# A change to a kernel

A Trainium2 kernel in raw Bass. Each change is traced through the code before it is run; then its result is given, and at the end why.

## The inputs

From the reference program:

~~~python
D_MODEL = 1024
BATCH = 1
SEQ = 256
DEPTH = 2
N_MEM = 256
ATT_GROUPS = ((128, 1), (512, 4), (2048, 16))
N_ATT_GROUPS = len(ATT_GROUPS)
ATT_HEADS = 4
ATT_HEAD_DIM = 128
ATT_WIDTH = ATT_HEADS * ATT_HEAD_DIM
Q_BLOCK = 128
HGRN_EXPAND = 128
HGRN_WIDTH = D_MODEL
HGRN_HEADS = HGRN_WIDTH // HGRN_EXPAND
HGRN_CHUNK = 64
D_FF = 2816
X_HEADS = 4
X_HEAD_DIM = D_MODEL // X_HEADS
ROPE_THETA = 10000.0
EPS = 1e-6
IN_SIZES = (N_ATT_GROUPS * ATT_WIDTH,) * 3 + (HGRN_WIDTH,) * 4 + (D_MODEL,) * 2
N_IN = sum(IN_SIZES)
HEAD_DIM = 64
D_MIX = D_MODEL
N_HEADS_A = 4
N_HEADS_B = 4
N_HEADS_C = D_MIX // HEAD_DIM - N_HEADS_A - N_HEADS_B
ROPE_DIM = HEAD_DIM // 4
ROPE_THETA_2 = 500000.0
MOBA_BLOCK = 256
MOBA_TOPK = 3
DSA_TOPK = 256
IDX_HEADS = 8
IDX_DIM = 64
N_MOD = 9
RMS_EPS = 1e-6
NEG = -1e30
D_IN = sum(SPLIT_SIZES)
_drawn_inputs = setup_inputs
def setup_inputs(seed=0):
    out = dict(first_inputs(seed))
    for name, value in second_inputs(seed + 1).items():
        if name != "x":
            out[name + "_2"] = value
    return out
def setup_inputs(seed=0):
    import zlib
    import numpy as np
    out = dict(_drawn_inputs(seed))
    spreads = {}
    factors = {'ffn1_norm': 3.086,
     'hgrn_head_norm': 4.608,
     'xattn_norm': 8.0,
     'mem_norm': 7.478,
     'ffn2_norm': 3.87,
     'qk_g_2': 8.0,
     'out_g_2': 4.01}
    for name, (base, spread) in spreads.items():
        noise = np.random.default_rng([zlib.crc32(name.encode()), seed]).standard_normal(out[name].shape)
        drawn = base * np.exp(spread * noise) if base else spread * noise
        out[name] = __import__('jax').numpy.asarray(drawn.astype(out[name].dtype))
    for name, factor in factors.items():
        out[name] = (out[name] * factor).astype(out[name].dtype)
    return out
~~~

## The kernel

This version passes the check below. Parts that the changes do not touch are left out, as marked.

~~~python
from contextlib import ExitStack
import numpy as np
import concourse.bass as bass
from concourse import mybir
F32 = mybir.dt.float32
F32R = mybir.dt.float32r
BF16 = mybir.dt.bfloat16
I32 = mybir.dt.int32
U8 = mybir.dt.uint8
ACT = mybir.ActivationFunctionType
ALU = mybir.AluOpType
AX = mybir.AxisListType
P = 128
T = 256
D = 1024
KD = D // P
DEPTH = 2
D_FF = 2816
CHUNKS = D_FF // T
EPS = 1e-6
GROUPS = ((128, 1), (512, 4), (2048, 16))
NG = len(GROUPS)
HEADS = 4
DH = 128
# ... lines 25 to 30 left out
TILE = 2048
FFN_TILES = 3 * CHUNKS
TWO_PI = 2 * np.pi
FFN_A = 0
MIX = FFN_A + FFN_TILES
# ... lines 36 to 42 left out
X_Q = M_KV1 + 6
X_O = X_Q + 4
FFN_B = X_O + 4
TILES_1 = FFN_B + FFN_TILES
HD = 64
HA, HB, HC = 4, 4, 8
# ... lines 49 to 68 stand in the diff
USES_2 = [(TILES_2 - j + RING - 1) // RING for j in range(RING)]
V1_FFN1, V1_MIX, V1_HEAD, V1_X, V1_MEM, V1_FFN2 = (KD * i for i in range(6))
V1_W = 6 * KD
V2_NORM, V2_OUT, V2_QK, V2_ADA = 0, 3 * KD, 4 * KD, 4 * KD + 4
V2_W = V2_ADA + 72
VEC_1 = 0
VEC_2 = VEC_1 + DEPTH * V1_W
VEC_LB = VEC_2 + DEPTH * V2_W
VEC_FIN = VEC_LB + DEPTH * KD
VEC_C = VEC_FIN + KD
VEC_INV = VEC_C + KD
VEC_W = VEC_INV + 1
# ... lines 81 to 90 left out
RUN = 64
class Chain:
    def __init__(self, eng, sem):
        self.eng, self.sem, self.n = eng, sem, 0
    def __call__(self, ins):
# ... lines 96 to 102 stand in the diff
        def sem(name):
            return ctx.enter_context(nc.semaphore(name))
        ring = sb("ring", [P, RING, TILE])
        x = sb("x", [P, KD, T])
        h = sb("h", [P, KD, T])
        mem = sb("mem", [P, KD, T])
        ffn_x_at = nc.sbuf_base
        qk = sb("qk", [P, 24, T])
        val = sb("val", [P, 2, NG * HEADS * DH])
        ffn_w_at = nc.sbuf_base
        hq = sb("hq", [P, KD, T])
        hk = sb("hk", [P, KD, T])
        hb = sb("hb", [P, KD, T])
        hi = sb("hi", [P, 2, D])
        a_hg = sb("a_hg", [P, HG, 3, P])
        att = sb("att", [P, HEADS, T])
        assert nc.sbuf_base - ffn_w_at == SPLITS * 2 * TILE * 4
        w_hi = nc.alloc_sbuf_tensor_at("w_hi", [P, SPLITS, TILE], F32R, offset=ffn_w_at)
        w_lo = nc.alloc_sbuf_tensor_at("w_lo", [P, SPLITS, TILE], F32R, offset=ffn_w_at + SPLITS * TILE * 4)
# ... lines 122 to 125 left out
        e_buf = [sb("e0", [P, KD, T]), sb("e1", [P, KD, T])]
        prob = [sb("prob0", [P, 9 * P]), sb("prob1", [P, 9 * P])]
        prob_t = sb("prob_t", [P, NG, 3 * P])
        con_sb = sb("con_sb", [P, C_W])
        vec_sb = sb("vec_sb", [P, VEC_W])
        lm = sb("lm", [P, LEVELS, P], U8)
        cos1 = sb("cos1", [P, T])
        sin1 = sb("sin1", [P, T])
        rope_a = sb("rope_a", [P, 2, T])
        rope_b = sb("rope_b", [P, 2, T])
# ... lines 136 to 142 stand in the diff
        small2 = sb("small2", [P, 2 * IDX])
        one = sb("one", [P, 1])
        eps = sb("eps", [P, 1])
        silu_c = sb("silu_c", [P, KD])
# ... lines 147 to 152 stand in the diff
        ident, ones = C(C_ID, P), C(C_ONE, P)
        loaded = [sem(f"slot_loaded{j}") for j in range(RING)]
        first = sem("tile_done")
        s = {"tile_done": first}
        for name in (
            "dve_chain", "act_chain", "pool_chain", "w_hi_ready", "w_lo_ready", "silu_done", "hidden_step", "prod_done", "x_ready", "sq_ready",
            "ss_ready", "var_ready", "rstd_ready", "h_ready", "evac_done", "forget_exp", "forget_ready", "log_ready",
            "cumsum_ready", "decay_arg", "decay_exp", "e_ready", "level_done", "level_used", "a_zeroed", "rot_done",
# ... lines 161 to 167 stand in the diff
            s[name] = sem(name)
        nums = [v.num for v in s.values()]
        layer_sems = range(min(nums), max(nums) + 1)
        S = type("S", (), s)
        def slot_wait(pe, l, block, p, m=0):
            j = p % RING
            if block == 1:
                before = l * (16 * USES_1[j]) + 16 * (p // RING + 1)
            else:
                before = l * (16 * USES_2[j]) + 16 * (DEPTH * USES_1[j] + p // RING + 1)
            pe.wait_ge(loaded[j], before + m * 16 if not isinstance(m, int) else before)
        def block_w(p, k, n):
            return ring[:, p % RING, k * T + n * P:k * T + (n + 1) * P]
        def project(pe, l, block, p, bank, src, m=0, start=True):
            slot_wait(pe, l, block, p, m)
            for n in range(2):
                for k in range(KD):
                    mm = nc.tensor.matmul(ps[:, bank, n * T:(n + 1) * T], block_w(p, k, n), src[:, k, :],
                                          start=(k == 0), stop=(k == KD - 1))
            mm.then_inc(S.tile_done, 1)
        def project_tok(pe, l, block, p, bank, src):
            slot_wait(pe, l, block, p)
# ... lines 190 to 194 left out
            mm.then_inc(S.tile_done, 1)
        def stream_in(sp, l, tiles, base, last_layer):
            full = tiles // RING
            with sp.Fori(1, full) as g:
                for j in range(RING):
                    sp.wait_ge(S.tile_done, g * RING + (j - RING + 1))
                    sp.dma_start(ring[:, j, :], tile_at(g * RING + l * tiles + (base + j))).then_inc(loaded[j], 16)
            for p in range(full * RING, tiles):
                sp.wait_ge(S.tile_done, p - RING + 1)
                sp.dma_start(ring[:, p % RING, :], tile_at(l * tiles + (base + p))).then_inc(loaded[p % RING], 16)
            def ahead(l):
                for j in range(RING):
                    last = (tiles - 1 - j) // RING * RING + j
                    sp.wait_ge(S.tile_done, last + 1)
                    sp.dma_start(ring[:, j, :], tile_at(l * tiles + (base + tiles + j))).then_inc(loaded[j], 16)
# ... lines 210 to 217 left out
        def norm_act(act, chain, n, x_count, sq, src=x, between=None):
            for half in range(2):
                if x_count:
                    act.wait_ge(S.x_ready, x_count)
# ... lines 222 to 228 left out
        def norm_pe(pe, n, sq):
# ... lines 230 to 233 left out
            mm.then_inc(S.ss_ready, 1)
# ... lines 235 to 238 left out
        def rstd_dve(dve, chain, n):
            dve.wait_ge(S.ss_ready, n + 1)
            nc.vector.tensor_scalar(var[:], ps[:, 0, 0:T], 1.0 / D, EPS, ALU.mult, ALU.add).then_inc(S.var_ready, 1)
            dve.wait_ge(S.rstd_ready, n + 1)
            refine(chain, rstd[:], var[:])
        def norm_dve(dve, chain, n, x_count, gain, shift=None, src=x, dst=h, split=False, stats=True, between=None):
            if x_count:
                dve.wait_ge(S.x_ready, x_count)
            for k in range(KD):
                ins = nc.vector.tensor_scalar(dst[:, k, :], src[:, k, :], gain[:, k:k + 1], None, ALU.mult)
            chain(ins)
            if between:
                between()
            if stats:
                rstd_dve(dve, chain, n)
            for half in range(2):
                part = dst[:, 4 * half:4 * half + 4, :]
                ins = nc.vector.tensor_tensor(part, part, rstd[:].unsqueeze(1).broadcast_to([P, 4, T]), ALU.mult)
                if shift is not None:
                    chain(ins)
                    for k in range(4 * half, 4 * half + 4):
                        ins = nc.vector.tensor_scalar(dst[:, k, :], dst[:, k, :], shift[:, k:k + 1], None, ALU.add)
                if split:
                    chain(ins)
                    hi_, lo = (b[:, 4 * half:4 * half + 4, :] for b in (h_hi, h_lo))
                    chain(nc.vector.tensor_copy(hi_, part))
                    ins = nc.vector.tensor_tensor(lo, part, hi_.bitcast(F32), ALU.subtract)
                ins.then_inc(S.h_ready, 1)
        def triple(out, hi_w, lo_w, hi_x, lo_x, start, stop, group=False):
# ... lines 268 to 271 left out
        def ffn_pe(pe, p0, f, n):
            def split_wait(t, m):
                pe.wait_ge(S.w_lo_ready, count(f, t, m))
            def gate_up(i, t, bank, m, inputs=None):
                for which, done in ((0, S.silu_done), (1, S.prod_done)):
                    pe.wait_ge(done, i + (CHUNKS * f + 1))
# ... lines 278 to 286 left out
                    mm.then_inc(S.tile_done, 1)
            def down(i, t, buf, m):
                pe.wait_ge(S.prod_done, i + (CHUNKS * f + 3))
                split_wait(t, m)
                for k in range(2):
                    for d in range(KD):
                        w = slice(k * D + d * P, k * D + (d + 1) * P)
# ... lines 294 to 296 left out
                mm.then_inc(S.tile_done, 1)
            for b in range(4):
                nc.tensor.matmul(ps[:, 4 + b, :], zeros[:, 0:P], zeros[:], start=True, stop=True)
            pe.wait_ge(S.h_ready, 2 * n + 1)
            gate_up(0, 0, 0, 0, inputs=2 * n + 2)
            with pe.Fori(0, CHUNKS // 2) as m:
                for b in range(2):
                    t = 2 + 3 * b
# ... lines 305 to 310 stand in the diff
        def done(p0, t, m):
            return p0 + t + 1 if isinstance(m, int) else m * RING + (p0 + t + 1)
        def first_high(act, l, block, p0, tiles=range(SPLITS)):
            for t in tiles:
                slot_wait(act, l, block, p0 + t)
                nc.scalar.activation(w_hi[:, t, :], ring[:, (p0 + t) % RING, :], ACT.Copy).then_inc(S.w_hi_ready, 1)
        def ffn_act(act, l, block, p0, f):
            def split(t, m):
                if isinstance(m, int) and t >= FFN_TILES:
                    return
                act.wait_ge(S.tile_done, done(p0, t - SPLITS, m))
                slot_wait(act, l, block, p0 + t, m)
                nc.scalar.activation(w_hi[:, t % SPLITS, :], ring[:, (p0 + t) % RING, :],
                                     ACT.Copy).then_inc(S.w_hi_ready, 1)
            def silu(t, b, m):
                act.wait_ge(S.tile_done, done(p0, t, m))
                nc.scalar.activation(g_buf[b], ps[:, b, :], ACT.Silu).then_inc(S.silu_done, 1)
# ... lines 328 to 351 left out
        def ffn_dve(dve, p0, f, split_before):
            def split(t, m):
                low_split(dve, p0, f, t, m)
            def gated(i, t, b, m):
                dve.wait_ge(S.silu_done, i + (CHUNKS * f + 3))
                dve.wait_ge(S.tile_done, done(p0, t, m))
# ... lines 358 to 383 left out
        def residual(dve, p_last, bank, scale):
            for b in range(4):
                dve.wait_ge(S.tile_done, p_last(b) + 1)
                if isinstance(scale, float):
                    part = x[:, 2 * b:2 * b + 2, :].rearrange("p k t -> p (k t)")
                    nc.vector.scalar_tensor_tensor(out=part, in0=ps[:, bank + b, :], scalar=scale, in1=part,
                                                   op0=ALU.mult, op1=ALU.add).then_inc(S.x_ready, 1)
                else:
# ... lines 392 to 395 left out
                    ins.then_inc(S.x_ready, 1)
        with nc.Block() as block:
            @block.sync
            def _(sp):
                sp.dma_start(con_sb[:], con[:, 0:C_W]).then_inc(S.load, 16)
                sp.dma_start(vec_sb[:], vec).then_inc(S.load, 16)
                sp.dma_start(pos_i[:], pos.broadcast_to([P, T])).then_inc(S.load, 16)
                sp.dma_start(e_buf[1][:].rearrange("p k t -> p (k t)")[:, 0:LEVELS * P], lmask).then_inc(S.load, 16)
                sp.dma_start(mem[:], mem_t.rearrange("(k p) t -> p k t", p=P)).then_inc(S.load, 16)
                sp.dma_start(x[:], x_t.rearrange("(k p) t -> p k t", p=P)).then_inc(S.load, 16)
                for j in range(RING):
                    sp.dma_start(ring[:, j, :], stream[j]).then_inc(loaded[j], 16)
                sp.wait_ge(S.load, 96)
            @block.gpsimd
            def _(pool):
                nc.gpsimd.memset(zeros[:], 0.0)
# ... lines 412 to 417 left out
            def _(act):
                chain = Chain(act, S.act_chain)
                act.wait_ge(S.load, 96)
                act.wait_ge(S.vec_ready, 1)
                norm_act(act, chain, 0, 0, e_buf[0], mem)
                act.wait_ge(S.decay_arg, 1)
                nc.scalar.activation(lb[:], lb[:], ACT.Exp).then_inc(S.decay_exp, 1)
# ... lines 425 to 430 stand in the diff
                dve.wait_ge(S.load, 96)
                nc.vector.tensor_copy(lm[:].rearrange("p a b -> p (a b)"),
                                      e_buf[1][:].rearrange("p k t -> p (k t)")[:, 0:LEVELS * P])
                rstd_dve(dve, chain, 0)
                nc.vector.tensor_tensor(mem[:], mem[:], rstd[:].unsqueeze(1).broadcast_to([P, KD, T]), ALU.mult)
                lbv = vec_sb[:, VEC_LB:VEC_LB + DEPTH * KD].rearrange("p (l k) -> p l k", l=DEPTH)
                top = small[:, 0:KD]
                chain(nc.vector.tensor_tensor(top, lbv[:, 0, :], lbv[:, 1, :], ALU.max))
                nc.vector.tensor_tensor(lb[:], lbv, top.unsqueeze(1).broadcast_to([P, DEPTH, KD]),
                                        ALU.subtract).then_inc(S.decay_arg, 1)
                dve.wait_ge(S.decay_exp, 1)
                chain(nc.vector.tensor_tensor(top, lb[:, 0, :], lb[:, 1, :], ALU.add))
                chain(nc.vector.reciprocal(top, top))
                chain(nc.vector.tensor_tensor(lb[:], lb[:], top.unsqueeze(1).broadcast_to([P, DEPTH, KD]), ALU.mult))
                chain(nc.vector.tensor_tensor(lb[:, 1, :], lb[:, 0, :], lb[:, 1, :], ALU.add))
# ... lines 446 to 454 left out
                for table, quarter in ((sin1, 0.0), (cos1, 0.25)):
# ... lines 456 to 458 left out
                    chain(nc.vector.scalar_tensor_tensor(out=table[:], in0=turn, scalar=-c1, in1=ang,
                                                         op0=ALU.mult, op1=ALU.add))
                    for c in (c2, c3):
                        chain(nc.vector.scalar_tensor_tensor(out=table[:], in0=turn, scalar=-c, in1=table[:],
                                                             op0=ALU.mult, op1=ALU.add))
                    chain(nc.vector.tensor_scalar(table[:], table[:], quarter * TWO_PI, None, ALU.add))
                    pi = float(np.nextafter(np.float32(np.pi), np.float32(0)))
# ... lines 466 to 473 left out
            v = buf[:].rearrange("p k (g two c) -> p (k g) two c", two=2, c=half)
            return v[:, :, 0, :], v[:, :, 1, :]
# ... lines 476 to 483 stand in the diff
                if n >= 3:
                    pe.wait_ge(S.evac_done, n - 2)
# ... lines 486 to 590 left out
            pe.wait_ge(S.o_ready, 1)
# ... lines 592 to 600 left out
            for j in range(2):
                p = M_YA + j
                slot_wait(pe, l, 1, p)
# ... lines 604 to 608 left out
                mm.then_inc(S.tile_done, 1)
# ... lines 610 to 622 left out
            pe.wait_ge(S.x_ready, 8)
# ... lines 624 to 649 left out
            def x_weigh(hd):
                pe.wait_ge(S.pt_ready, HEADS + hd + 1)
                pt = prob_t[:].rearrange("p a b -> p (a b)")
                for dt in range(2):
                    for kt in range(2):
                        c = hd * XHD + dt * P
                        mm = nc.tensor.matmul(ps[:, hd, dt * T:(dt + 1) * T], val[:, kt, c:c + P],
# ... lines 657 to 666 left out
            pe.wait_ge(S.att_ready, 2 * HEADS)
            for b in range(4):
                project(pe, l, 1, X_O + b, 4 + b, e_buf[1])
# ... lines 670 to 681 stand in the diff
                src = ps[:, bank, :]
                if len(out.shape) == 3:
                    src = src.rearrange("p (a t) -> p a t", a=2)
                nc.scalar.activation(out, src, func, scale=scale).then_inc(S.evac_done, 1)
# ... lines 686 to 696 left out
            for i in range(LEVELS + 1):
                for n in (2 * i, 2 * i + 1):
                    dst = qk[:, 2 * n:2 * n + 2, :] if n < 12 else val[:, :, (n - 12) * T:(n - 11) * T]
# ... lines 700 to 790 left out
        def one_dve(dve, l):
            chain = Chain(dve, S.dve_chain)
            dve.sem_inc(S.prod_done, 2)
            chain(nc.vector.tensor_copy(v_now[:, 0:V1_W], vec_sb[:, bass.ds(l * V1_W + VEC_1, V1_W)]))
            chain(nc.vector.tensor_copy(lb_now[:, 1, :], lb[:].rearrange("p l k -> p (l k)")[:, bass.ds(l * KD, KD)]))
            nc.vector.tensor_scalar(lb_now[:, 0, :], lb_now[:, 1, :], -1.0, 1.0, ALU.mult, ALU.add)
            nc.vector.memset(small[:, 15:16], 0.0).then_inc(S.vec_ready, 1)
            norm_dve(dve, chain, 0, 0, v_now[:, V1_FFN1:V1_FFN1 + KD], split=True,
                     between=lambda: first_low(dve, FFN_A, 0, (0,)))
# ... lines 800 to 805 stand in the diff
            for hd in range(HG):
                ins = nc.vector.tensor_scalar(hk[:, hd, :], hk[:, hd, :], lb_now[:, 0, hd:hd + 1],
                                              lb_now[:, 1, hd:hd + 1], ALU.mult, ALU.add)
            chain(ins)
            nc.vector.tensor_scalar(hb[:], hk[:], 2.0 ** -64, None, ALU.max).then_inc(S.forget_ready, 1)
            chain(nc.vector.tensor_scalar(hk[:], hk[:], -1.0, 1.0, ALU.mult, ALU.add))
# ... lines 812 to 815 left out
            nc.vector.tensor_tensor_scan(b_flat, keep, b_flat, 0.0, ALU.mult, ALU.add).then_inc(S.cumsum_ready, 1)
            dve.wait_ge(S.cumsum_ready, 1)
            def args(i):
# ... lines 819 to 825 left out
                if half == 2 * RUN:
                    e = e_buf[i % 2][:].rearrange("p k (c n) -> p k c n", n=RUN)
                    b = hb[:].rearrange("p k (c n) -> p k c n", n=RUN)
                    end = [b[:, :, c, RUN - 1:RUN].broadcast_to([P, KD, RUN]) for c in range(3)]
# ... lines 830 to 833 left out
                    nc.vector.tensor_tensor(e[:, :, 0, :], e[:, :, 0, :], end[1], ALU.add).then_inc(S.decay_arg, 1)
# ... lines 835 to 849 left out
            def gather(i):
                if i == 0:
                    dve.wait_ge(S.a_zeroed, 1)
                for g in range(2):
# ... lines 854 to 857 left out
                    else:
                        src = ps[:, 4 + 2 * g:6 + 2 * g, :].rearrange("p b (a two t) -> p (b a) two t", a=2, two=2)
# ... lines 860 to 884 left out
            nc.vector.tensor_scalar(hq_flat, ps[:, 4:8, :].rearrange("p b t -> p (b t)"), 1.0 / P, EPS,
                                    ALU.mult, ALU.add).then_inc(S.o_var, 1)
# ... lines 887 to 895 left out
            ins.then_inc(S.o_ready, 1)
# ... lines 897 to 926 left out
            for hd in range(HEADS):
                parts = ((ps[:, 4, 0:3 * P], 0, 3 * P),
# ... lines 929 to 934 left out
            for b in range(4):
                dve.wait_ge(S.tile_done, M_YB + b + 1)
                part = e_buf[0][:, 2 * b:2 * b + 2, :].rearrange("p k t -> p (k t)")
                nc.vector.scalar_tensor_tensor(out=part, in0=part, scalar=1.0, in1=ps[:, 4 + b, :],
                                               op0=ALU.add, op1=ALU.mult).then_inc(S.yb_used, 1)
            dve.wait_ge(S.yb_used, 4)
            for j in range(2):
                dve.wait_ge(S.tile_done, M_YA + j + 1)
                part = e_buf[1][:, 4 * j:4 * j + 4, :].rearrange("p k t -> p (k t)")
                nc.vector.scalar_tensor_tensor(out=part, in0=part, scalar=1.0,
                                               in1=ps[:, 2 * j:2 * j + 2, :].rearrange("p b t -> p (b t)"),
                                               op0=ALU.add, op1=ALU.mult).then_inc(S.ya_used, 1)
                dve.wait_ge(S.ya_used, j + 1)
                nc.vector.tensor_tensor(part, part, e_buf[0][:, 4 * j:4 * j + 4, :].rearrange("p k t -> p (k t)"),
                                        ALU.add).then_inc(S.merged, 1)
            residual(dve, lambda b: M_OUT + b, 0, 0.5)
            norm_dve(dve, chain, 2, 8, v_now[:, V1_X:V1_X + KD])
# ... lines 952 to 963 left out
            first_low(dve, FFN_B, 1, range(SPLITS))
            residual(dve, lambda b: X_O + b, 4, 1.0)
# ... lines 966 to 972 stand in the diff
                part = qk[:, 2 * n:2 * n + 2, :]
                pool.wait_ge(S.evac_done, 12 + n + 1)
                if n >= 1:
                    pool.wait_ge(S.rope_done, n)
                nc.gpsimd.tensor_tensor(rope_a[:], part, cos1[:].unsqueeze(1).broadcast_to([P, 2, T]),
# ... lines 978 to 980 left out
                nc.gpsimd.tensor_tensor(part, rope_a[:], rope_b[:], ALU.add).then_inc(S.rope_done, 1)
            pool.wait_ge(S.scores_done, HEADS)
            pool.wait_ge(S.vec_ready, 1)
            for k in range(KD):
# ... lines 985 to 990 stand in the diff
                def _(sp):
                    stream_in(sp, l, TILES_1, 0, False)
# ... lines 993 to 1005 left out
        with nc.Block() as block:
            @block.sync
            def _(sp):
                sp.dma_start(con_sb[:, C_OWN:C_W], con[:, C_OWN + C_NEXT:C_W + C_NEXT]).then_inc(S.load, 16)
                sp.wait_ge(S.load, 16)
            @block.tensor
            def _(pe):
# ... lines 1013 to 1019 stand in the diff
                rstd_dve(dve, Chain(dve, S.dve_chain), 0)
                for k in range(KD):
                    nc.vector.scalar_tensor_tensor(out=x[:, k, :], in0=x[:, k, :],
                                                   scalar=vec_sb[:, VEC_FIN + k:VEC_FIN + k + 1], in1=rstd[:],
# ... lines 1024 to 1032 left out
        m8 = hb[:].rearrange("p k t -> p (k t)")[:, 6 * P:6 * P + 16]
        relu = e_buf[0][:].rearrange("p k t -> p (k t)").rearrange("p (u n) -> p u n", u=4)
        st = a_hg[:].rearrange("p a b c -> p (a b c)").rearrange("p (u n) -> p u n", u=8)
# ... lines 1036 to 1060 stand in the diff
            def tile(n):
                p = Z_QI + n
                if n >= 3:
                    pe.wait_ge(S.evac_done, n - 2)
                if n == 2:
                    slot_wait(pe, l, 2, p)
# ... lines 1067 to 1075 left out
                    mm.then_inc(S.tile_done, 1)
# ... lines 1077 to 1080 left out
            def head_sums(j):
                pe.wait_ge(S.head_sq, j - NORMED + 1)
                pe.wait_ge(S.rot_scaled, j)
                nc.tensor.matmul(ps[:, 3, :], C(C_BD, P),
                                 e_buf[1][:, 2 * (j - NORMED):2 * (j - NORMED) + 2, :].rearrange("p k t -> p (k t)"),
                                 start=True, stop=True).then_inc(S.head_ss, 1)
            def rotate(j):
                at, n = ropes[j]
                if j >= NORMED:
                    pe.wait_ge(S.head_ready, j - NORMED + 1)
# ... lines 1091 to 1109 left out
            for u, (qt, heads) in enumerate(units):
                pe.wait_ge(S.ki_ready, 1)
# ... lines 1112 to 1147 left out
            def sums(c):
# ... lines 1149 to 1154 left out
                nc.tensor.matmul(ps[:, 2, P:T], ones, ll[:, T:3 * P], start=False, stop=True,
# ... lines 1156 to 1158 left out
            def weigh(n, w, v, bank, ready, used, done):
# ... lines 1160 to 1163 left out
                nc.tensor.matmul(ps[r, bank, 0:T], val[:, 0, v:v + HD], w[:, 0:T], start=True, stop=False,
                                 skip_group_check=True)
                nc.tensor.matmul(ps[r, bank, P:T], val[:, 1, v:v + HD], w[:, T:3 * P], start=False, stop=True,
                                 skip_group_check=True).then_inc(done, 1)
            for n in range(HEADS_2 + 1):
# ... lines 1169 to 1176 stand in the diff
                    sums(i)
                    weigh(i, pt2[:, i % 2, :], i * HD, 7, S.pt_ready, S.att_ready, S.pv_done)
                    weigh(i, st[:, 6 + i % 2, :], (HEADS_2 + i) * HD, 3, S.a_ready, S.o_copied, S.o_done)
            for b in range(4):
# ... lines 1181 to 1183 left out
                    pe.wait_ge(S.pt_ready, HEADS_2)
                mm = nc.tensor.matmul(ps[:, 4 + b, :], C(C_BD, P),
                                      e_buf[0][:, 2 * b:2 * b + 2, :].rearrange("p k t -> p (k t)"),
# ... lines 1187 to 1201 stand in the diff
                    pe.wait_ge(S.sq_ready, 5 + k // 4 + 1)
                mm = nc.tensor.matmul(ps[:, 0, 0:T], ones, e_buf[0][:, k, :], start=(k == 0), stop=(k == KD - 1))
            mm.then_inc(S.ss_ready, 1)
        def two_act(act, l):
            chain = Chain(act, S.act_chain)
            act.sem_inc(S.silu_done, 2)
# ... lines 1208 to 1213 stand in the diff
                act.wait_ge(S.tile_done, p + 1)
                src = ps[:, n % 3, :].rearrange("p (a t) -> p a t", a=2)
                if n == 2:
                    nc.scalar.activation(fq[0:HD, 4, :], ps[0:HD, 2, 0:T], ACT.Copy)
                    nc.scalar.activation(w_idx[:], ps[:, 2, T:T + 2 * IDX], ACT.Copy).then_inc(S.evac_done, 1)
                elif n < 2:
                    nc.scalar.activation(fq[:, 2 * n:2 * n + 2, :], src, ACT.Copy).then_inc(S.evac_done, 1)
                elif n < 7:
# ... lines 1222 to 1224 left out
                    nc.scalar.activation(e_buf[1][:, 2 * (n - 3):2 * (n - 3) + 2, :], src,
                                         ACT.Square).then_inc(S.head_sq, 1)
                    nc.scalar.activation(fq[:, at:at + 2, :], src, ACT.Copy).then_inc(S.evac_done, 1)
                elif n < 11:
                    nc.scalar.activation(val[:, :, (n - 7) * T:(n - 6) * T], src, ACT.Copy).then_inc(S.evac_done, 1)
                else:
                    at = 13 + 2 * (n - 11)
                    nc.scalar.activation(fq[:, at:at + 2, :], src, ACT.Copy).then_inc(S.evac_done, 1)
            def head_rstd(j):
                i = j - NORMED
                act.wait_ge(S.head_var, i + 1)
                part = e_buf[1][:, 2 * i:2 * i + 2, :]
                chain(nc.scalar.activation(part, e_buf[0][:, 2 * i:2 * i + 2, :], ACT.Ln))
                nc.scalar.activation(part, part, ACT.Exp, scale=-0.5).then_inc(S.head_rs, 1)
# ... lines 1239 to 1241 left out
            nc.scalar.activation(fq[HD:P, 4, :], fq[0:HD, 4, :], ACT.Copy).then_inc(S.ki_ready, 1)
# ... lines 1243 to 1245 left out
            act.wait_ge(S.head_ready, N_ROPE - NORMED)
# ... lines 1247 to 1296 left out
        def two_dve(dve, l):
            chain = Chain(dve, S.dve_chain)
            dve.sem_inc(S.prod_done, 2)
            chain(nc.vector.tensor_copy(v_now[:], vec_sb[:, bass.ds(l * V2_W + VEC_2, V2_W)]))
# ... lines 1301 to 1326 stand in the diff
                if j >= NORMED:
                    i = j - NORMED
                    vv, rr = (e[:, 2 * i:2 * i + 2, :].rearrange("p k t -> p (k t)") for e in e_buf)
                    dve.wait_ge(S.head_ss, i + 1)
                    nc.vector.tensor_scalar(vv, ps[:, 3, :], 1.0 / HD, EPS, ALU.mult, ALU.add).then_inc(S.head_var, 1)
                    dve.wait_ge(S.head_rs, i + 1)
# ... lines 1333 to 1336 left out
                    nc.vector.scalar_tensor_tensor(out=part, in0=part, scalar=v_now[:, g:g + 1],
                                                   in1=e_buf[1][:, 2 * i:2 * i + 2, :].rearrange("p k t -> p (k t)"),
                                                   op0=ALU.mult, op1=ALU.mult).then_inc(S.head_ready, 1)
# ... lines 1340 to 1348 left out
            for u, (qt, heads) in enumerate(units):
                dve.wait_ge(S.relu_ready, u + 1)
                part = score[:, 0:P] if qt == 0 else score[:, P:3 * P]
                for i, j in enumerate(heads):
                    w = w_idx[:, qt * IDX + j:qt * IDX + j + 1]
                    src = relu[:, u % 4, unit_cols(qt, i)]
# ... lines 1355 to 1378 left out
            def soften(n):
# ... lines 1380 to 1384 left out
                nc.vector.scalar_tensor_tensor(out=p[:, 0:3 * P], in0=ps[:, 4 + n % 2, 0:3 * P], scalar=HD ** -0.5,
                                               in1=mask, op0=ALU.mult, op1=ALU.add).then_inc(S.scores_read, 1)
# ... lines 1387 to 1397 left out
            for n in range(HEADS_2 + 1):
                if n < HEADS_2:
                    soften(n)
                    dve.wait_ge(S.z_done, n + 1)
                    nc.vector.scalar_tensor_tensor(out=st[:, n % 2, :], in0=ps[:, n % 2, 0:3 * P], scalar=HD ** -0.5,
                                                   in1=C(C_M3, 3 * P), op0=ALU.mult,
                                                   op1=ALU.add).then_inc(S.zm_ready, 1)
# ... lines 1405 to 1408 left out
                    nc.vector.scalar_tensor_tensor(out=st[:, 4 + n % 2, :], in0=st[:, n % 2, :], scalar=0.0,
                                                   in1=st[:, 2 + n % 2, :], op0=ALU.max,
                                                   op1=ALU.add).then_inc(S.l_ready, 1)
# ... lines 1412 to 1420 left out
            nc.vector.tensor_scalar(vv, ps[:, 4:8, :].rearrange("p b t -> p (b t)"), 1.0 / HD, EPS,
                                    ALU.mult, ALU.add).then_inc(S.o_var, 1)
            dve.wait_ge(S.o_rstd, 1)
            refine(chain, rr, vv)
            for k in range(KD):
                ins = nc.vector.scalar_tensor_tensor(out=hk[:, k, :], in0=hk[:, k, :],
# ... lines 1427 to 1443 stand in the diff
                if j >= NORMED:
                    pool.wait_ge(S.head_ready, j - NORMED + 1)
# ... lines 1446 to 1449 left out
                nc.gpsimd.tensor_tensor(rope_a[0:r, 0:n, :], part,
                                        con_sb[0:r, C_COS:C_COS + T].unsqueeze(1).broadcast_to([r, n, T]),
                                        ALU.mult).then_inc(S.pool_chain, 1)
                pool.wait_ge(S.pool_chain, j + 1)
# ... lines 1454 to 1459 stand in the diff
                def _(sp):
                    stream_in(sp, l, TILES_2, DEPTH * TILES_1, True)
# ... lines 1462 to 1524 left out
def by_columns(w):
    n = w.shape[1] // T
    return w.reshape(KD, P, n, T).transpose(2, 1, 0, 3).reshape(n, P, TILE)
def by_ffn(gate, up, down):
    g, u = by_columns(gate), by_columns(up)
    d = down.reshape(CHUNKS, 2, P, D).transpose(0, 2, 1, 3).reshape(CHUNKS, P, TILE)
    tiles = [g[0], u[0]]
    for i in range(1, CHUNKS):
        tiles += [g[i], u[i], d[i - 1]]
    return tiles + [d[CHUNKS - 1]]
def layer_one(a, l):
# ... lines 1536 to 1540 left out
    tiles = by_ffn(gu[:, :D_FF], gu[:, D_FF:], a["ffn1_w_down"][l])
    for part in (fb, qb, ib, q, k, v, og, ga, gb, a["w_hgrn_branch"][l]):
        tiles += list(by_columns(part))
    tiles += list(a["w_att_branch"][l].reshape(HEADS, P, 2, 512).transpose(2, 1, 0, 3).reshape(2, P, TILE))
    kv = list(by_columns(a["xattn_wkv"][l]))
    tiles += kv[:2] + list(by_columns(a["w_mix_out"][l])) + kv[2:]
    tiles += list(by_columns(a["xattn_wq"][l])) + list(by_columns(a["xattn_wo"][l]))
    gu = a["ffn2_w_gu"][l]
    tiles += by_ffn(gu[:, :D_FF], gu[:, D_FF:], a["ffn2_w_down"][l])
    assert len(tiles) == TILES_1
    return tiles
def layer_two(a, l):
# ... lines 1553 to 1555 left out
    part, at = {}, 0
    for name, size in zip(names, sizes):
        part[name] = w[:, at:at + size]
# ... lines 1559 to 1572 stand in the diff
def vectors(a):
    cols = []
    for l in range(DEPTH):
        cols += [columns(a[n][l]) for n in ("ffn1_norm", "mix_norm", "hgrn_head_norm", "xattn_norm", "mem_norm",
                                            "ffn2_norm")]
    for l in range(DEPTH):
        cols += [columns(a["norm_g_2"][l]).reshape(P, 3 * KD), columns(a["out_g_2"][l])]
        cols += [np.concatenate([a["qk_g_2"][l].T] * 2, axis=0)]
        cols += [columns(a["b_ada_2"][l])]
    cols += [columns(a["hgrn_lower_bounds"]).reshape(P, DEPTH * KD), columns(a["final_norm"])]
    cols += [columns(a["c_2"][0])]
    inv = np.float32(10000.0) ** (-np.arange(0, DH, 2, dtype=np.float32) / np.float32(DH))
    cols += [np.concatenate([inv, inv]).astype(np.float32)[:, None]]
    out = np.concatenate(cols, axis=1)
    assert out.shape[1] == VEC_W
    return np.ascontiguousarray(out)
def kernel(**inputs):
    import concourse.bacc as bacc
    from concourse.bass_utils import run_bass_kernel_spmd as run
    a = {k: np.asarray(v) for k, v in inputs.items()}
    tiles = []
    for l in range(DEPTH):
        tiles += layer_one(a, l)
# ... lines 1596 to 1604 stand in the diff
    args = [nc.dram_tensor(n, v.shape, mybir.dt.from_np(v.dtype), kind="ExternalInput").ap()
            for n, v in arrays.items()]
    args.append(nc.dram_tensor("out_t", (D, T), F32, kind="ExternalOutput").ap())
    program(nc, *args)
    r = run(nc, [arrays], core_ids=[0])
    return np.ascontiguousarray(r.results[0]["out_t"].T)[None]
~~~

## The check

Each version is built for the chip and then run in the instruction-level simulator with its race detector on. The run must end, and the outputs must be finite and agree with the reference within bounds. A version can fail by a data race, a semaphore race, a deadlock, NaN or inf, wrong values, a read of memory that it has not written, or a refusal by the build. The simulator fills memory that was never written with NaN and refuses most reads of bytes that still belong to an earlier tile.

## Change 1, to the kernel above

~~~diff
--- before.py
+++ after.py
@@ -49,20 +49,18 @@
 IDX = 8
 ROPE_DIM = 16
 TOPK = min(256, T // 4)
-ADA = 0
-N_FRONT = KD
-N_MID = 3 * KD // 2
-N_LATE = 2 * KD
-FFN_C = ADA + N_FRONT
-ADA_MID = FFN_C + FFN_TILES
-Z_QI = ADA_MID + N_MID
+ADA_TILES = 9 * D // T
+PER_FFN = CHUNKS
+ADA_SLOTS = 4 * DEPTH * PER_FFN
+MODS = 9 * KD
+FFN_C = 0
+Z_QI = FFN_C + FFN_TILES
 Z_KI = Z_QI + 2
 Z_B = Z_KI + 1
 Z_A = Z_B + 2
 Z_V = Z_A + 2
 Z_C = Z_V + 4
-Z_LATE = Z_C + 4
-Z_O = Z_LATE + N_LATE
+Z_O = Z_C + 4
 FFN_D = Z_O + 4
 TILES_2 = FFN_D + FFN_TILES
 USES_1 = [(TILES_1 - j + RING - 1) // RING for j in range(RING)]
@@ -96,7 +94,7 @@
         self.n += 1
         ins.then_inc(self.sem, 1)
         self.eng.wait_ge(self.sem, self.n)
-def program(nc, x_t, mem_t, pos, stream, vec, con, lmask, out):
+def program(nc, x_t, mem_t, pos, stream, ada, vec, con, lmask, out):
     with ExitStack() as ctx:
         def sb(name, shape, dt=F32):
             return ctx.enter_context(nc.sbuf_tensor(name, shape, dt))
@@ -136,7 +134,8 @@
         rstd = sb("rstd", [P, T])
         var = sb("var", [P, T])
         v_now = sb("v_now", [P, V2_W])
-        mod = sb("mod", [P, 72])
+        mod = sb("mod", [P, MODS])
+        mod_sum = sb("mod_sum", [P, 2 * ADA_SLOTS])
         lb = sb("lb", [P, DEPTH, KD])
         lb_now = sb("lb_now", [P, 2, KD])
         small = sb("small", [P, 16])
@@ -147,6 +146,7 @@
         zeros = sb("zeros", [P, 512], BF16)
         pos_i = sb("pos_i", [P, T], I32)
         g_buf = [prob[0][:, 0:512], prob[1][:, 0:512]]
+        ada_acc = val[:].rearrange("p a v -> p (a v)")[:, 0:PER_FFN * T].rearrange("p (u n) -> p u n", n=T)
         ps = ctx.enter_context(nc.psum_tensor("ps", [P, 8, 512], F32))
         def C(at, n):
             return con_sb[:, at:at + n]
@@ -161,7 +161,7 @@
             "rot_scaled", "rope_done", "o_done", "o_copied", "o_ss", "o_var", "o_rstd", "o_ready", "scores_done",
             "scores_read", "max_ready", "exp_ready", "probs_ready", "pt_done", "pt_ready", "pv_done",
             "att_ready", "yb_used", "ya_used", "merged", "mem_ready", "store", "load", "vec_ready",
-            "ada_done", "mod_ready", "head_sq", "head_ss", "head_var", "head_rs", "head_ready", "ki_ready",
+            "ada_loaded", "ada_step", "ada_done", "ada_summed", "mod_ready", "head_sq", "head_ss", "head_var", "head_rs", "head_ready", "ki_ready",
             "logit_done", "relu_ready", "relu_used", "mask_ready", "z_done", "zm_ready", "soft_ready",
             "l_ready", "cum_done", "arg_ready", "a_ready", "wi_ready", "last",
         ):
@@ -305,6 +305,42 @@
                     gate_up(2 * m + (1 + b), t, (1 + b) % 2, m)
                     down(2 * m + b, t + 2, b, m)
             down(CHUNKS - 1, FFN_TILES - 1, (CHUNKS - 1) % 2, 0)
+        def ada_pool(pool, l, first, done, step, free):
+            def load(i):
+                pool.dma_start(e_buf[(i + 1) % 2][:].rearrange("p k t -> p (k t)"),
+                               ada[bass.ds(l * (2 * PER_FFN) + (first + i), 1)].rearrange("o p n -> p (o n)")
+                               ).then_inc(S.ada_loaded, 16)
+            def product(i):
+                w = e_buf[(i + 1) % 2]
+                pool.wait_ge(S.ada_loaded, 16 * (done + i + 1))
+                at = step + 3 * i
+                nc.gpsimd.tensor_tensor(w[:], w[:], silu_c[:].unsqueeze(2).broadcast_to([P, KD, T]),
+                                        ALU.mult).then_inc(S.ada_step, 1)
+                pool.wait_ge(S.ada_step, at + 1)
+                nc.gpsimd.tensor_tensor(w[:, 0:4, :], w[:, 0:4, :], w[:, 4:8, :], ALU.add).then_inc(S.ada_step, 1)
+                pool.wait_ge(S.ada_step, at + 2)
+                nc.gpsimd.tensor_tensor(w[:, 0:2, :], w[:, 0:2, :], w[:, 2:4, :], ALU.add).then_inc(S.ada_step, 1)
+                pool.wait_ge(S.ada_step, at + 3)
+                nc.gpsimd.tensor_tensor(ada_acc[:, i, :], w[:, 0, :], w[:, 1, :], ALU.add).then_inc(S.ada_done, 1)
+            for i in range(2):
+                free(i)
+                load(i)
+            for i in range(PER_FFN):
+                product(i)
+                if i + 2 < PER_FFN:
+                    pool.wait_ge(S.ada_done, done + i + 1)
+                    load(i + 2)
+        def ada_pe(pe, done):
+            pe.wait_ge(S.ada_done, done + PER_FFN)
+            for i in range(PER_FFN):
+                for n in range(2):
+                    mm = nc.tensor.matmul(ps[:, 1, 2 * i + n:2 * i + n + 1], ada_acc[:, i, n * P:(n + 1) * P],
+                                          ones[:, 0:1], start=True, stop=True)
+            mm.then_inc(S.ada_summed, 1)
+        def ada_dve(dve, l, chain, first, n):
+            dve.wait_ge(S.ada_summed, n)
+            chain(nc.vector.tensor_copy(mod_sum[:, bass.ds(l * (4 * PER_FFN) + 2 * first, 2 * PER_FFN)],
+                                        ps[:, 1, 0:2 * PER_FFN]))
         def count(f, t, m):
             c = FFN_TILES * f + t + 1
             return c if isinstance(m, int) else m * RING + c
@@ -425,6 +461,7 @@
                 act.wait_ge(S.rot_scaled, 1)
                 nc.scalar.activation(sin1[:], sin1[:], ACT.Sin)
                 nc.scalar.activation(cos1[:], cos1[:], ACT.Sin)
+                nc.scalar.activation(silu_c[:], vec_sb[:, VEC_C:VEC_C + KD], ACT.Silu)
             @block.vector
             def _(dve):
                 chain = Chain(dve, S.dve_chain)
@@ -476,8 +513,8 @@
         def one_pe(pe, l):
             norm_pe(pe, 0, e_buf[0])
             ffn_pe(pe, FFN_A, 0, 0)
-            norm_wait = 4
-            pe.wait_ge(S.x_ready, norm_wait)
+            ada_pe(pe, 0)
+            pe.wait_ge(S.x_ready, 4)
             norm_pe(pe, 1, e_buf[0])
             pe.wait_ge(S.h_ready, 4)
             for n in range(12):
@@ -670,12 +707,14 @@
             pe.wait_ge(S.x_ready, 12)
             norm_pe(pe, 3, e_buf[0])
             ffn_pe(pe, FFN_B, 1, 3)
+            ada_pe(pe, PER_FFN)
         def one_act(act, l):
             chain = Chain(act, S.act_chain)
             act.sem_inc(S.silu_done, 2)
             norm_act(act, chain, 0, 0, e_buf[0], between=lambda: first_high(act, l, 1, FFN_A, (0,)))
             first_high(act, l, 1, FFN_A, range(1, SPLITS))
             ffn_act(act, l, 1, FFN_A, 0)
+            act.wait_ge(S.ada_done, PER_FFN)
             norm_act(act, chain, 1, 4, e_buf[0])
             def evac(p, out, bank, func=ACT.Copy, scale=1.0):
                 act.wait_ge(S.tile_done, p + 1)
@@ -800,6 +839,7 @@
             ffn_dve(dve, FFN_A, 0, 1)
             residual(dve, lambda b: FFN_A + FFN_TILES - 1, 4, 0.5)
             norm_dve(dve, chain, 1, 4, v_now[:, V1_MIX:V1_MIX + KD])
+            ada_dve(dve, l, chain, 0, 1)
             dve.wait_ge(S.evac_done, 4)
             chain(nc.vector.tensor_scalar(hk[:], hk[:], 1.0, None, ALU.add))
             chain(nc.vector.reciprocal(hk[:], hk[:]))
@@ -966,7 +1006,14 @@
             norm_dve(dve, chain, 3, 12, v_now[:, V1_FFN2:V1_FFN2 + KD], split=True)
             ffn_dve(dve, FFN_B, 1, SPLITS)
             residual(dve, lambda b: FFN_B + FFN_TILES - 1, 4, 0.5)
+            ada_dve(dve, l, chain, PER_FFN, 2)
         def one_pool(pool, l):
+            def free_a(i):
+                if i == 1:
+                    pool.wait_ge(S.ss_ready, 1)
+            def free_b(i):
+                pool.wait_ge(S.tile_done, X_O + 4) if i == 0 else pool.wait_ge(S.ss_ready, 4)
+            ada_pool(pool, l, 0, 0, 0, free_a)
             pool.wait_ge(S.x_ready, 4)
             nc.gpsimd.memset(a_hg[:], 0.0).then_inc(S.a_zeroed, 1)
             for n in range(12):
@@ -985,6 +1032,7 @@
                 ins = nc.gpsimd.tensor_scalar(qk[:, 16 + k, :], mem[:, k, :], v_now[:, V1_MEM + k:V1_MEM + k + 1],
                                               1.0, ALU.mult, ALU.mult)
             ins.then_inc(S.mem_ready, 1)
+            ada_pool(pool, l, PER_FFN, PER_FFN, 3 * PER_FFN, free_b)
         with nc.Fori(0, DEPTH) as l:
             with nc.Block() as block:
                 @block.sync
@@ -1013,7 +1061,6 @@
                 norm_pe(pe, 0, e_buf[0])
             @block.scalar
             def _(act):
-                nc.scalar.activation(silu_c[:], vec_sb[:, VEC_C:VEC_C + KD], ACT.Silu)
                 norm_act(act, Chain(act, S.act_chain), 0, 0, e_buf[0])
             @block.vector
             def _(dve):
@@ -1036,25 +1083,13 @@
         pt2 = prob_t
         units = [(0, (0, 2, 4, 6)), (0, (1, 3, 5, 7))] + [(1, hs) for hs in ((0, 2), (1, 3), (4, 6), (5, 7))]
         HEADS_2 = HA + HB
-        LATE_AT = 3 * P
         def unit_cols(qt, i):
             n = P * (qt + 1)
             return slice(i * n, (i + 1) * n)
-        def modulation(pe, l, p0, tiles, bank, at):
-            for j in tiles:
-                slot_wait(pe, l, 2, p0 + j)
-                for n in range(2):
-                    c = at + 2 * j + n
-                    for k in range(KD):
-                        mm = nc.tensor.matmul(ps[:, bank, c:c + 1], block_w(p0 + j, k, n), silu_c[:, k:k + 1],
-                                              start=(k == 0), stop=(k == KD - 1))
-                mm.then_inc(S.tile_done, 1)
         def two_pe(pe, l):
             norm_pe(pe, 0, e_buf[0])
-            modulation(pe, l, ADA, range(N_FRONT), 3, 0)
             ffn_pe(pe, FFN_C, 0, 0)
-            modulation(pe, l, ADA_MID, range(KD // 2), 1, 0)
-            modulation(pe, l, ADA_MID, range(KD // 2, N_MID), 3, 0)
+            ada_pe(pe, 0)
             pe.wait_ge(S.x_ready, 4)
             norm_pe(pe, 1, e_buf[0])
             pe.wait_ge(S.h_ready, 4)
@@ -1169,8 +1204,6 @@
                 if n < HEADS_2:
                     scores(n)
                     sticks(n)
-                if n == 0:
-                    modulation(pe, l, Z_LATE, range(N_LATE // 2), 2, LATE_AT)
                 if n >= 1:
                     i = n - 1
                     flip(i)
@@ -1187,15 +1220,13 @@
                                       start=True, stop=True)
             mm.then_inc(S.o_ss, 1)
             pe.wait_ge(S.arg_ready, HEADS_2)
-            modulation(pe, l, Z_LATE, range(N_LATE // 2, N_LATE), 2, LATE_AT)
             pe.wait_ge(S.o_ready, 1)
             for b in range(4):
-                if b == 2:
-                    pe.wait_ge(S.mod_ready, 1)
                 project(pe, l, 2, Z_O + b, b, hk)
             pe.wait_ge(S.x_ready, 8)
             norm_pe2(pe)
             ffn_pe(pe, FFN_D, 1, 2)
+            ada_pe(pe, PER_FFN)
         def norm_pe2(pe):
             for k in range(KD):
                 if k % 4 == 0:
@@ -1208,6 +1239,7 @@
             norm_act(act, chain, 0, 0, e_buf[0])
             first_high(act, l, 2, FFN_C)
             ffn_act(act, l, 2, FFN_C, 0)
+            act.wait_ge(S.ada_done, PER_FFN)
             norm_act(act, chain, 1, 4, e_buf[0])
             def evac(n):
                 p = Z_QI + n
@@ -1301,26 +1333,31 @@
             rstd_dve(dve, chain, 0)
             first_low(dve, FFN_C, 0, (0,))
             parts = [mod[:, i * KD:(i + 1) * KD] for i in range(9)]
-            def add_bias(group, end, src):
+            def add_bias(group, end):
                 to = slice(group * KD, end * KD)
-                chain(nc.vector.tensor_tensor(mod[:, to], src, v_now[:, V2_ADA + to.start:V2_ADA + to.stop], ALU.add))
+                chain(nc.vector.tensor_tensor(mod[:, to], mod_sum[:, bass.ds(l * MODS + to.start, to.stop - to.start)],
+                                              v_now[:, V2_ADA + to.start:V2_ADA + to.stop], ALU.add))
+            def ada_dve_two(first, n):
+                dve.wait_ge(S.ada_summed, n)
+                chain(nc.vector.tensor_copy(
+                    mod_sum[:, bass.ds(l * (4 * PER_FFN) + (4 * DEPTH * PER_FFN + 2 * first), 2 * PER_FFN)],
+                    ps[:, 1, 0:2 * PER_FFN]))
             def gain(i):
                 chain(nc.vector.scalar_tensor_tensor(out=parts[3 * i + 1], in0=parts[3 * i + 1], scalar=1.0,
                                                      in1=v_now[:, V2_NORM + i * KD:V2_NORM + (i + 1) * KD],
                                                      op0=ALU.add, op1=ALU.mult))
-            dve.wait_ge(S.tile_done, ADA + N_FRONT)
-            add_bias(0, 2, ps[:, 3, 0:2 * KD])
+            add_bias(0, 5)
             gain(0)
+            gain(1)
+            chain(nc.vector.tensor_scalar(parts[2], parts[2], 0.5, None, ALU.mult))
             norm_dve(dve, chain, 0, 0, parts[1], parts[0], split=True, stats=False)
             ffn_dve(dve, FFN_C, 0, 1)
-            dve.wait_ge(S.tile_done, ADA_MID + KD // 2)
-            add_bias(2, 3, ps[:, 1, 0:KD])
-            chain(nc.vector.tensor_scalar(parts[2], parts[2], 0.5, None, ALU.mult))
             residual(dve, lambda b: FFN_C + FFN_TILES - 1, 4, parts[2])
-            dve.wait_ge(S.tile_done, ADA_MID + N_MID)
-            add_bias(3, 5, ps[:, 3, KD:3 * KD])
-            gain(1)
             norm_dve(dve, chain, 1, 4, parts[4], parts[3])
+            ada_dve_two(0, 1)
+            add_bias(5, 9)
+            gain(2)
+            chain(nc.vector.tensor_scalar(parts[8], parts[8], 0.5, None, ALU.mult))
             def rope(j):
                 at, n = ropes[j]
                 r = HD if n == 1 else P
@@ -1427,17 +1464,19 @@
                                                      scalar=v_now[:, V2_OUT + k:V2_OUT + k + 1],
                                                      in1=e_buf[1][:, k, :], op0=ALU.mult, op1=ALU.mult)
             ins.then_inc(S.o_ready, 1)
-            dve.wait_ge(S.tile_done, Z_LATE + N_LATE)
-            add_bias(5, 9, ps[:, 2, LATE_AT:LATE_AT + 2 * N_LATE])
-            dve.sem_inc(S.mod_ready, 1)
-            gain(2)
-            chain(nc.vector.tensor_scalar(parts[8], parts[8], 0.5, None, ALU.mult))
             first_low(dve, FFN_D, 1, (0,))
             residual(dve, lambda b: Z_O + b, 0, parts[5])
             norm_dve(dve, chain, 2, 8, parts[7], parts[6], split=True)
             ffn_dve(dve, FFN_D, 1, 1)
             residual(dve, lambda b: FFN_D + FFN_TILES - 1, 4, parts[8])
+            ada_dve_two(PER_FFN, 2)
         def two_pool(pool, l):
+            def free_c(i):
+                if i == 1:
+                    pool.wait_ge(S.ss_ready, 1)
+            def free_d(i):
+                pool.wait_ge(S.o_ready, 1) if i == 0 else pool.wait_ge(S.ss_ready, 3)
+            ada_pool(pool, l, 2 * DEPTH * PER_FFN, 0, 0, free_c)
             for j, (at, n) in enumerate(ropes):
                 r = HD if n == 1 else P
                 part = fq[0:r, at:at + n, :]
@@ -1454,6 +1493,7 @@
                 pool.wait_ge(S.rot_scaled, j + 1)
                 nc.gpsimd.tensor_tensor(part, rope_a[0:r, 0:n, :], rope_b[0:r, 0:n, :],
                                         ALU.add).then_inc(S.rope_done, 1)
+            ada_pool(pool, l, 2 * DEPTH * PER_FFN + PER_FFN, PER_FFN, 3 * PER_FFN, free_d)
         with nc.Fori(0, DEPTH) as l:
             with nc.Block() as block:
                 @block.sync
@@ -1559,14 +1599,11 @@
         at += size
     ki = np.zeros((D, T), w.dtype)
     ki[:, :HD], ki[:, HD:HD + IDX] = part["ki"], part["wi"]
-    ada = list(by_columns(a["w_ada_2"][l]))
-    tiles = ada[:N_FRONT]
-    tiles += by_ffn(a["ffn_w1_2"][l, 0], a["ffn_w3_2"][l, 0], a["ffn_w2_2"][l, 0])
-    tiles += ada[N_FRONT:N_FRONT + N_MID]
+    tiles = by_ffn(a["ffn_w1_2"][l, 0], a["ffn_w3_2"][l, 0], a["ffn_w2_2"][l, 0])
     for w_ in (part["qi"], ki, part["qb"], part["kb"], part["qa"], part["ka"], part["va"], part["vb"],
                part["vc"], part["qc"], part["kc"]):
         tiles += list(by_columns(w_))
-    tiles += ada[N_FRONT + N_MID:] + list(by_columns(a["w_out_2"][l]))
+    tiles += list(by_columns(a["w_out_2"][l]))
     tiles += by_ffn(a["ffn_w1_2"][l, 1], a["ffn_w3_2"][l, 1], a["ffn_w2_2"][l, 1])
     assert len(tiles) == TILES_2
     return tiles
@@ -1596,9 +1633,12 @@
     for l in range(DEPTH):
         tiles += layer_two(a, l)
     con, lm = constants()
+    mods = np.zeros((ADA_SLOTS, P, TILE), np.float32)
+    for l in range(DEPTH):
+        mods[l * ADA_TILES:(l + 1) * ADA_TILES] = by_columns(a["w_ada_2"][l])
     arrays = {
         "x_t": np.ascontiguousarray(a["x"][0].T), "mem_t": np.ascontiguousarray(a["mem"][0].T),
-        "pos": np.ascontiguousarray(a["positions"]), "stream": np.stack(tiles), "vec": vectors(a),
+        "pos": np.ascontiguousarray(a["positions"]), "stream": np.stack(tiles), "ada": mods, "vec": vectors(a),
         "con": con, "lmask": lm,
     }
     nc = bacc.Bacc("TRN2", target_bir_lowering=False, num_devices=1)
~~~

### Trace

1. Inventory of the diff.
   - Constants: `FFN_C = 0`, `Z_O = Z_C + 4`, PER_FFN = 11, ADA_TILES = 36, ADA_SLOTS = 88, MODS = 72.
   - `program`: new DRAM argument `ada`.
   - SBUF: `mod_sum` [P, 176]; `ada_acc` lies over the first 2816 columns of `val`.
   - Semaphores: `ada_loaded`, `ada_step`, `ada_summed` are new.
   - `ada_pool`: DMA into `e_buf[1]` and `e_buf[0]`, products, tree adds. `ada_pe`: bank 1, columns 0 to 21. `ada_dve`: bank 1 to `mod_sum`.
   - The `silu_c` activation moves to the first block.
   - `one_pe`, `one_act`, `one_dve`, `one_pool` gain the calls.
   - `modulation` and `LATE_AT` go. `two_*` get the calls, and `add_bias` reads `mod_sum`.
   - Host: the ada tiles leave `stream` and become `mods` [88, P, 2048].

2. Tile counts. `Z_QI` = 33, then 2+1+2+2+4+4 gives `Z_O` = 48, `FFN_D` = 52 and `TILES_2` = 85. `layer_two` lists 33 FFN tiles, 15 projections, 4 output tiles and 33 FFN tiles, which is 85. The assertion holds, and the names and host order agree.

3. Is each modulation column written before it is read? Block 1 slots are `l*22 + first + i`: 0 to 21, then 22 to 43. Block 2 adds 44: layer 0 does 44 to 54 and 55 to 65, layer 1 does 66 to 76 and 77 to 87. Slot g fills columns 2g and 2g+1. Layer 0 reads columns 0 to 71 (tiles 0 to 35), done in block 1. Layer 1's `add_bias(0, 5)` reads 72 to 111, so up to tile 55, done in layer 0. `add_bias(5, 9)` reads to 143, tile 71, covered by `ada_dve_two(0, 1)` just above it. The largest column is 175 of 176.

4. Does `e_buf` come free in time? In `free_a`, load 0 fills `e_buf[1]` at layer start. Its earlier reader was the lmask copy in a previous block. Load 1 fills `e_buf[0]` after `ss_ready >= 1`, after the PE has read norm 0's squares. In `free_b`, `tile_done >= X_O + 4` follows the last projection from `e_buf[1]`, and `ss_ready >= 4` follows norm 3. The next writer of `e_buf[0]`, norm 1, is behind `act.wait_ge(S.ada_done, PER_FFN)`. Product 9 used `e_buf[0]`, and all eleven are complete at 11. These edges hold.

5. Does `ada_acc` collide with live `val`? In block 1's second pass the products start after the load gated by `X_O + 4`, and `x_weigh`, the last printed reader of `val`, precedes `X_O` on the PE. In the first pass, `ada_pe` reads `ada_acc` before the later projections whose `tile_done` releases ACT's evacuation into `val`. The Trainium skill's TensorE page says matmuls complete in program order, so the read is over. Whether the FFN's buffers at `ffn_x_at` reach `val` depends on the omitted lines 122 to 125.

6. Pool steps: each product makes three `ada_step` increments and one `ada_done`. With i = 0, at = 0 and the waits are 1, 2, 3. With i = 10, at = 30 and they are 31, 32, 33. The second pass starts at 33 with i = 0. The final add of product 0 is waited for by `ada_done >= done + 1` before load 2. Every Pool operand is in SBUF, so the engine may touch it.

7. Do `ada_loaded` waits identify their DMA? Load 0 and load 1 increment the same semaphore, with no completion wait between them. Product 0 waits for 16. While product 1 waits for 32, load 2 has already been issued. The DMA page (Trainium skill) says sixteen engines finish independently, and that two DMAs in flight on one semaphore can fill an intermediate count before the earlier data has landed. Here 16 can be built from parts of both loads. This is a real ambiguity. Overlap in the run depends on transfer time against `ss_ready` and on the roughly four Pool operations per trip, so a checker that follows one queue's actual completions may not meet it.

8. Bank 1 before `ada_pe`. `down(10)` waits `prod_done >= 13`, so all eleven gated products and the silu reads before them are complete. The PE's bank 1 writes in `ada_pe` come after. Each column is one closed matmul with `start=True, stop=True`, and nothing accumulates there across them.

9. Bank 1 after `ada_pe`, in `two_dve`. The order is `norm_dve(dve, chain, 1, 4, parts[4], parts[3])`, then `ada_dve_two(0, 1)`, whose copy reads `ps[:, 1, 0:2 * PER_FFN]`. `norm_dve` ends with `ins.then_inc(S.h_ready, 1)` for each half. Norm 0 brought it to 2, norm 1 brings it to 4. Thus `h_ready` = 4 is published before the bank 1 copy is issued.

10. The PE side of the same interval is `ada_pe(pe, 0)`, `x_ready >= 4`, norm 1, `pe.wait_ge(S.h_ready, 4)`, then the tiles. ACT reads tile n from `ps[:, n % 3, :]`, so tile 1 is written to bank 1, all 512 columns. Its printed waits are only `if n >= 3: pe.wait_ge(S.evac_done, n - 2)` and the stream slot. For n = 1 neither refers to DVE's copy. `ada_summed` runs from PE to DVE and nothing returns. Lines 1067 to 1075 are left out, but no semaphore is signalled by the copy other than the `chain` one that DVE itself waits on.

11. Could `h_ready` have covered it? In the removed code, bank 1 was read by `add_bias(2, 3, ps[:, 1, 0:KD])` before `residual`, hence before `h_ready` 4. The new read moved behind that increment. Tile 0 gives some delay in practice but no ordering. The pair is a DVE read and a PE write of the same bytes and bank; the PSUM page (Trainium skill) calls simultaneous access a collision error and asks for a semaphore guard by bank.

12. `one_dve` has the same shape: `norm_dve(... 1, 4 ...)` and then `ada_dve(dve, l, chain, 0, 1)`, with the PE released by `h_ready >= 4` into `for n in range(12)`. The printed guard `n >= 3 ... n - 2` fits three rotating banks, so n = 1 meets bank 1 already in layer 0. Its bank line is left out, while block 2's is settled by the printed evacuation. The second copies, at the ends of the layers, are followed by no PE write within the block.

13. Remaining places: `silu_c` is now written once in the first block, before any Pool read. `mod_ready` lost its increment and its wait together, so no deadlock arises. `mod_sum` adds 704 bytes; the total cannot be formed.

14. Weighing. Two orders are missing: the shared `ada_loaded` count, met early but dependent on how overlapping DMAs are judged, and the bank 1 read against the next projection, which no edge closes on any schedule. The forecast is a data race on PSUM bank 1, with a semaphore race on `ada_loaded` as the main alternative.

Verdict before the run: it fails with a data race (chance of passing: 7 in 100).

### Result

The version failed with a semaphore race.

~~~text
SemaphoreRace: Pool (I-4199) waits for semaphore $157 ada_loaded >= 16, which can be met by Pool (I-4189) (incremented it to 16) and also by Pool (I-4197) (incremented it to 32): on hardware the wait may pass after either.
~~~

## Trying a fix

Step 7 found it: I-4199 is product 0's wait for `ada_loaded` >= 16, I-4189 is load 0 and I-4197 is load 1. Each `e_buf` half needs its own load count. Steps 9 to 12 found the bank 1 read after `h_ready`, also mended, in both layer bodies.

~~~diff
--- before.py
+++ after.py
@@ -162,5 +162,5 @@
             "scores_read", "max_ready", "exp_ready", "probs_ready", "pt_done", "pt_ready", "pv_done",
             "att_ready", "yb_used", "ya_used", "merged", "mem_ready", "store", "load", "vec_ready",
-            "ada_loaded", "ada_step", "ada_done", "ada_summed", "mod_ready", "head_sq", "head_ss", "head_var", "head_rs", "head_ready", "ki_ready",
+            "ada_loaded", "ada_loaded_odd", "ada_step", "ada_done", "ada_summed", "mod_ready", "head_sq", "head_ss", "head_var", "head_rs", "head_ready", "ki_ready",
             "logit_done", "relu_ready", "relu_used", "mask_ready", "z_done", "zm_ready", "soft_ready",
             "l_ready", "cum_done", "arg_ready", "a_ready", "wi_ready", "last",
@@ -310,8 +310,8 @@
                 pool.dma_start(e_buf[(i + 1) % 2][:].rearrange("p k t -> p (k t)"),
                                ada[bass.ds(l * (2 * PER_FFN) + (first + i), 1)].rearrange("o p n -> p (o n)")
-                               ).then_inc(S.ada_loaded, 16)
+                               ).then_inc((S.ada_loaded, S.ada_loaded_odd)[i % 2], 16)
             def product(i):
                 w = e_buf[(i + 1) % 2]
-                pool.wait_ge(S.ada_loaded, 16 * (done + i + 1))
+                pool.wait_ge((S.ada_loaded, S.ada_loaded_odd)[i % 2], 16 * ((done + 1 - i % 2) // 2 + i // 2 + 1))
                 at = step + 3 * i
                 nc.gpsimd.tensor_tensor(w[:], w[:], silu_c[:].unsqueeze(2).broadcast_to([P, KD, T]),
@@ -839,6 +839,6 @@
             ffn_dve(dve, FFN_A, 0, 1)
             residual(dve, lambda b: FFN_A + FFN_TILES - 1, 4, 0.5)
+            ada_dve(dve, l, chain, 0, 1)
             norm_dve(dve, chain, 1, 4, v_now[:, V1_MIX:V1_MIX + KD])
-            ada_dve(dve, l, chain, 0, 1)
             dve.wait_ge(S.evac_done, 4)
             chain(nc.vector.tensor_scalar(hk[:], hk[:], 1.0, None, ALU.add))
@@ -1354,6 +1354,6 @@
             ffn_dve(dve, FFN_C, 0, 1)
             residual(dve, lambda b: FFN_C + FFN_TILES - 1, 4, parts[2])
+            ada_dve_two(0, 1)
             norm_dve(dve, chain, 1, 4, parts[4], parts[3])
-            ada_dve_two(0, 1)
             add_bias(5, 9)
             gain(2)
~~~

Even and odd loads now count apart; load i + 2 is issued only after product i. The first pass has six even and five odd loads, so the second starts at 96 and 80. The copies precede `h_ready` 4, while `ada_pe` needs nothing from norm 1, so no deadlock follows. One more semaphore should fit. The main remaining risk is a hidden overlap of `ada_acc` with buffers on omitted lines. Chance of passing: 82 in 100.

The patched version failed with a semaphore race.

~~~text
SemaphoreRace: Pool (I-4630) drains, which waits for semaphore $158 ada_loaded_odd to reach 320, the software DGE's count for the DMAs it queued on it, but the semaphore is at 160 after being decremented or cleared without a dma_reset: on hardware Pool is still waiting (dma_reset the semaphore before clearing it).
~~~

### A second try, on top of the first

The shared-count fault is gone; another one, hidden until now, shows: Pool's drain at I-4630 wants 320 on `ada_loaded_odd` and finds 160. A layer queues ten odd loads, 5 in each of two passes, so 16 * 10 = 160; two layers make 320. The names in `s` form `layer_sems`, which is likely cleared between layers by omitted lines, while the software DGE keeps its count. The change put Pool's load count into that range. The even count, 192 a layer, has the same slip. Load counts must survive the layer, so both go beside `loaded`, outside the range, and the waits must count across layers: 16 * 6 or 16 * 5 for each earlier pass, with 2 passes a layer and `first // PER_FFN` for the rest. This needs no reset call inside the omitted code.

~~~diff
--- before.py
+++ after.py
@@ -153,4 +153,5 @@
         ident, ones = C(C_ID, P), C(C_ONE, P)
         loaded = [sem(f"slot_loaded{j}") for j in range(RING)]
+        ada_loaded = [sem(f"ada_loaded{j}") for j in range(2)]
         first = sem("tile_done")
         s = {"tile_done": first}
@@ -162,5 +163,5 @@
             "scores_read", "max_ready", "exp_ready", "probs_ready", "pt_done", "pt_ready", "pv_done",
             "att_ready", "yb_used", "ya_used", "merged", "mem_ready", "store", "load", "vec_ready",
-            "ada_loaded", "ada_loaded_odd", "ada_step", "ada_done", "ada_summed", "mod_ready", "head_sq", "head_ss", "head_var", "head_rs", "head_ready", "ki_ready",
+            "ada_step", "ada_done", "ada_summed", "mod_ready", "head_sq", "head_ss", "head_var", "head_rs", "head_ready", "ki_ready",
             "logit_done", "relu_ready", "relu_used", "mask_ready", "z_done", "zm_ready", "soft_ready",
             "l_ready", "cum_done", "arg_ready", "a_ready", "wi_ready", "last",
@@ -310,8 +311,9 @@
                 pool.dma_start(e_buf[(i + 1) % 2][:].rearrange("p k t -> p (k t)"),
                                ada[bass.ds(l * (2 * PER_FFN) + (first + i), 1)].rearrange("o p n -> p (o n)")
-                               ).then_inc((S.ada_loaded, S.ada_loaded_odd)[i % 2], 16)
+                               ).then_inc(ada_loaded[i % 2], 16)
             def product(i):
                 w = e_buf[(i + 1) % 2]
-                pool.wait_ge((S.ada_loaded, S.ada_loaded_odd)[i % 2], 16 * ((done + 1 - i % 2) // 2 + i // 2 + 1))
+                per = (PER_FFN + 1 - i % 2) // 2
+                pool.wait_ge(ada_loaded[i % 2], l * (32 * per) + 16 * (per * (first // PER_FFN) + i // 2 + 1))
                 at = step + 3 * i
                 nc.gpsimd.tensor_tensor(w[:], w[:], silu_c[:].unsqueeze(2).broadcast_to([P, KD, T]),
~~~

Neither load count is cleared any more, so the drain should find 160 after layer 0 and 320 after layer 1. `first // PER_FFN` is 0, 1, 4 and 5, so the eight passes follow without a gap: the even count ends at 768 and the odd one at 640. Register-based waits have a model in `slot_wait`. What remains is a clear in omitted code that reaches further than `layer_sems`, or a later data race. Chance of passing: 80 in 100.

The patched version passed the check.

In the run that passed, the check found no load count cleared under the software DGE and no wait that two loads could meet; it was not run on a chip. The patch cures both load faults. The copies moved ahead of `norm_dve` close the bank 1 order by reading; no run tested them alone. Norm 1's gain multiplies now stand behind the wait for `ada_summed`. That omitted lines clear `layer_sems` was a guess; the message says only that the semaphore was decremented or cleared. The second try's "Load counts must survive the layer" is too strict: the message also allows a `dma_reset` before the clear.

## Why change 1 failed

The deciding rule stands in the first message and in the DMA page that step 7 uses: two DMAs in flight need separate semaphores where a wait must tell one from the other, because their engines finish independently and one transfer's early engines can fill the other's count. One wait for the total of all of them may share a semaphore, as `sp.wait_ge(S.load, 96)` does. An increment that a wait did not count is safe when it is ordered after the wait or after the increments that the wait counted; load 1 is issued before product 0's wait and does not wait for load 0, so it is ordered after neither. Before the change the modulation tiles came through `ring`, where `loaded[j]` counts one slot's loads and `tile_done` guards its reuse.

The second run adds a rule, from its message: the software DGE keeps its own count for each semaphore it queues DMAs on, and clearing that semaphore without a `dma_reset`, when Pool queues more DMAs on it afterwards, leaves Pool waiting at its drain. Before the change the printed lines issue no DMA from Pool. The `loaded` counts run on through the layers, with `l` in `slot_wait`.

For bank 1, the last read has to come before the increment that releases its next writer; the removed `add_bias(2, 3, ps[:, 1, 0:KD])` did.

On a chip product 0 could read parts of `e_buf[1]` that had not landed; that harm is not run.

The trace in hindsight. Step 7 found the cause, then discounted it: "a checker that follows one queue's actual completions may not meet it". That was assumed. The printed pair `load(0)`, `load(1)` and the wait for 16 already allow two increments to meet one wait, and the DMA page says the same queue gives no completion order. Step 14 ranked it below bank 1 although it called it "met early"; these loads stand at the start of `one_pool`, ahead of any `ada_pe`.

Step 1 lists `ada_loaded` as a new semaphore, but no step asks what happens to a count in `layer_sems` when a layer ends, which the second run showed to be a fault of its own.

Step 4 describes the lmask copy as the earlier reader of `e_buf[1]`, which fits only layer 0 of the first loop, and it never examines `free_c` or `free_d`.

Steps 9 to 12 concern a further fault: the copy of bank 1 follows the `h_ready` increments that release the PE. On the printed lines nothing orders block 2's tile 1 after it. No run reported this race. The patched version lacks it: both copies now stand before `norm_dve`.

To carry over. When a prefetch loop keeps two DMAs in flight, list every increment that can be outstanding at each wait; if two share one semaphore, and the later is ordered neither after the wait nor after the increments that the wait counts, the intermediate count identifies neither, even on one queue, and the fault does not depend on how long the transfers take. When the DMAs are issued from Pool, ask also whether anything clears their semaphore between passes without a `dma_reset`.
